# A change to a kernel

A Trainium2 kernel in Tile. Each change is traced through the code before it is run; then its result is given, and at the end why.

## The inputs

From the reference program:

~~~python
D_MODEL = 1024
BATCH = 1
SEQ = 256
DEPTH = 2
DEC_BATCH = 1
DEC_SEQ = 1024
PAST_LEN = 256
GRID_W = 64
N_MIXERS = 2
MIX_WIDTH = D_MODEL
DA_HEADS = 8
DA_DH = 64
DA_DV = 2 * DA_DH
DA_IN = 2 * DA_HEADS * 2 * DA_DH + DA_HEADS * DA_DV + MIX_WIDTH
MLA_HEADS = 8
MLA_Q_LORA = 384
MLA_KV_LORA = 256
MLA_NOPE = 128
MLA_ROPE = 64
MLA_DV = 128
MLA_IN = MLA_Q_LORA + MLA_KV_LORA + MLA_ROPE + MIX_WIDTH
ROPE_THETA = 10000.0
NORM_EPS = 1e-6
Q_BLOCK = 128
kernel_name = 'diffmla_prefix_diffusion_step'
F32 = jnp.float32
_drawn_inputs = setup_inputs
def setup_inputs(seed: int = 0) -> dict:
    key = jax.random.key(seed)
    ks = iter(jax.random.split(key, 32))
    n_diff = (DEPTH + 1) // 2
    n_mla = DEPTH // 2
    def nrm(shape, scale=1.0):
        return jax.random.normal(next(ks), shape, F32) * scale
    def gain(shape):
        return 1.0 + nrm(shape, 0.05)
    return {
        'x_prompt': nrm((BATCH, SEQ, D_MODEL)),
        'x_sample': nrm((DEC_BATCH, DEC_SEQ, D_MODEL)),
        'cache_diff_k': nrm((DEC_BATCH, n_diff, PAST_LEN, DA_HEADS, 2, DA_DH)),
        'cache_diff_v': nrm((DEC_BATCH, n_diff, PAST_LEN, DA_HEADS, DA_DV)),
        'cache_mla_ckv': nrm((DEC_BATCH, n_mla, PAST_LEN, MLA_KV_LORA)),
        'cache_mla_kpe': nrm((DEC_BATCH, n_mla, PAST_LEN, MLA_ROPE)),
        'c': nrm((DEC_BATCH, D_MODEL)),
        'c_ctx': nrm((D_MODEL,)),
        'w_ada': nrm((DEPTH, D_MODEL, 3 * D_MODEL), 0.5 * D_MODEL ** -0.5),
        'b_ada': nrm((DEPTH, 3 * D_MODEL), 0.01),
        'g_pre': gain((DEPTH, D_MODEL)),
        'g_post': gain((DEPTH, D_MODEL)),
        'w_out': nrm((DEPTH, MIX_WIDTH, D_MODEL), MIX_WIDTH ** -0.5),
        'da_w_in': nrm((n_diff, D_MODEL, DA_IN), D_MODEL ** -0.5),
        'da_lam_q1': nrm((n_diff, DA_DH), 0.1),
        'da_lam_k1': nrm((n_diff, DA_DH), 0.1),
        'da_lam_q2': nrm((n_diff, DA_DH), 0.1),
        'da_lam_k2': nrm((n_diff, DA_DH), 0.1),
        'da_g_sub': gain((n_diff, DA_DV)),
        'mla_w_in': nrm((n_mla, D_MODEL, MLA_IN), D_MODEL ** -0.5),
        'mla_g_qa': gain((n_mla, MLA_Q_LORA)),
        'mla_w_qb': nrm((n_mla, MLA_Q_LORA, MLA_HEADS * (MLA_NOPE + MLA_ROPE)), MLA_Q_LORA ** -0.5),
        'mla_g_kva': gain((n_mla, MLA_KV_LORA)),
        'mla_w_kvb': nrm((n_mla, MLA_KV_LORA, MLA_HEADS * (MLA_NOPE + MLA_DV)), MLA_KV_LORA ** -0.5),
    }
def setup_inputs(seed=0):
    import zlib
    import numpy as np
    out = dict(_drawn_inputs(seed))
    spreads = {}
    factors = {'cache_mla_kpe': 3.976,
     'b_ada': 2.78,
     'g_post': 2.84,
     'da_lam_q1': 200.0,
     'da_lam_k1': 2.86,
     'da_lam_q2': 2.905,
     'da_g_sub': 4.059,
     'mla_g_qa': 8.0}
    for name, (base, spread) in spreads.items():
        noise = np.random.default_rng([zlib.crc32(name.encode()), seed]).standard_normal(out[name].shape)
        drawn = base * np.exp(spread * noise) if base else spread * noise
        out[name] = __import__('jax').numpy.asarray(drawn.astype(out[name].dtype))
    for name, factor in factors.items():
        out[name] = (out[name] * factor).astype(out[name].dtype)
    return out
~~~

## The kernel

This version passes the check below. Parts that the changes do not touch are left out, as marked.

~~~python
from contextlib import ExitStack
import concourse.bass as bass
import concourse.tile as tile
from concourse import mybir
from concourse.masks import make_identity
from concourse._compat import with_exitstack
F32 = mybir.dt.float32
F32R = mybir.dt.float32r
BF16 = mybir.dt.bfloat16
AF = mybir.ActivationFunctionType
ALU = mybir.AluOpType
AX = mybir.AxisListType
PSUM = bass.MemoryType.PSUM
DRAM = bass.MemoryType.DRAM
P = 128
D = 1024
KC = 8
H = 8
EPS = 1e-6
NPAIR = 5
CTXP = 4
class Ctx:
    pass
class Feeder:
    def __init__(self, gen):
        self.gen = gen
        self.done = 0.0
    def to(self, ns):
        while self.done < ns:
            v = next(self.gen, None)
            if v is None:
                return
            self.done += v
class Later:
    def __init__(self, every):
        self.every = every
        self.n = 0
        self.queue = []
    def add(self, gen, delay, key=None):
        self.queue.append((self.n + delay, gen, key))
    def tick(self):
        self.n += 1
        if self.n % self.every == 0 and self.queue and self.queue[0][0] <= self.n:
            self.step()
    def step(self):
        if next(self.queue[0][1], self) is self:
            self.queue.pop(0)
            return False
        return True
    def finish(self, key):
        while any(k == key for _, _, k in self.queue):
            self.step()
def drain(gen):
    for _ in gen:
        pass
def f32(ap):
    return ap.bitcast(F32)
class K:
    P1 = "v0 k0 q0 k1 q1 k2 q2 k3 q3"
    P2 = "v1 a0 a1 v2 g0 a2 v3 a3 g1 a4 g2 a5 y3"
    DA, DB, DC = "kpqv", "kpqkkpp", "pvvv"
    QO, QE, KS, VS = (3, 3, 6, 7), (2, 4, 7, 11), (3, 5, 6, 6), (6, 7, 8, 9, 10, 10, 12)
    AS, PS = (2, 2, 3, 3, 4, 4, 5, 5, 5, 6, 7, 7), (0, 1, 2, 3, 4, 5, 7, 10, 12, 13, 15)
    HD, HE = 28, 3
    HL = (1, 2, 3, 5, 6, 7)
    AC = 480.0
    DP, DT = 1, 3
    ORDER = (0, 1, CTXP, 2, 3)
    FEV, FOD, FX = (0.4, 0.4, 0.6, 1.0, 2.0, 0.4), (0.1, 0.1, 0.2, 0.3, 0.3, 0.1), (0.0, 0.0, 1.0, 1.6, 0.5, 0.6)
    def __init__(self, tc, I, O):
        self.tc = tc
        self.LO = [tc.nc.gpsimd, tc.nc.vector]
        self.nc = tc.nc
        self.I = I
        self.O = O
        self.n = 0
    def t(self, pool, shape, tag, dt=F32, bufs=None):
        self.n += 1
        kw = {} if bufs is None else {"bufs": bufs}
        return pool.tile(list(shape), dt, tag=tag, name=f"{tag}_{self.n}", **kw)
    @staticmethod
    def x_pair(pr, lat, ctx):
        rows = lat[0, pr * 256:(pr + 1) * 256] if pr < CTXP else ctx[0]
        return rows.rearrange("(t p) n -> p t n", p=P)
    def constants(self, cp, tmp, ps):
        nc, I = self.nc, self.I
# ... lines 87 to 96 left out
        self.mhalf = self.t(cp, [P, 2], "mhalf")
        nc.gpsimd.memset(self.mhalf, -0.5)
        pt = self.t(ps, [P, 512], "pj")
        nc.tensor.transpose(pt[:, 0:96], rb, self.ident[:96, :96])
# ... lines 101 to 111 left out
    def lam_consts(self, cp, tmp, xp):
        nc, I = self.nc, self.I
# ... lines 114 to 128 left out
        cl = self.t(cp, [P, 1], "lamcl")
        nc.vector.tensor_scalar(out=cl, in0=mx, scalar1=0.0, scalar2=40.0, op0=ALU.max, op1=ALU.min)
        self.negl = self.t(cp, [P, 2], "negl")
        nc.vector.memset(self.negl[:, 1:2], 0.0)
        nc.vector.tensor_scalar(out=self.negl[:, 0:1], in0=cl, scalar1=-1.0, scalar2=0.0, op0=ALU.mult, op1=ALU.add)
        gs = self.t(tmp, [P, 1], "gsub")
        nc.scalar.dma_start(gs, I["da_g_sub"][0].unsqueeze(1))
        self.gsub = self.t(cp, [P, 1], "gsub4")
        nc.vector.tensor_scalar(out=self.gsub, in0=gs, scalar1=0.4, scalar2=0.0, op0=ALU.mult, op1=ALU.add)
    def ada_cond(self, pool):
        nc = self.nc
        self.cond4 = self.t(pool, [P, KC, 4], "cond4", F32R)
        nc.vector.tensor_copy(self.cond4[:, :, 0:2], self.silc)
        nc.vector.tensor_tensor(out=self.cond4[:, :, 2:4], in0=self.silc, in1=f32(self.cond4[:, :, 0:2]),
                                op=ALU.subtract)
        self.bias1 = self.t(pool, [P, 6, KC], "bias1")
        nc.vector.tensor_copy(self.bias1, self.cols[:, 6:12, :])
        for l in range(2):
            nc.vector.tensor_scalar(out=self.bias1[:, 3 * l + 1, :], in0=self.cols[:, 7 + 3 * l, :], scalar1=1.0,
                                    scalar2=1.0, op0=ALU.add, op1=ALU.mult)
    def ada_item(self, l, ch, pj, pool, mtag, mw=512):
        W = self.I["w_ada"][l].rearrange("(kc p) n -> p kc n", p=P)
        def gen(ws):
            pt = self.t(pj(), [P, 512], "pj")
            for k, w in enumerate(ws):
                for j in range(2):
                    self.nc.tensor.matmul(pt[0:4, :], self.cond4[:, k, :], w[j], start=(k + j == 0),
                                          stop=(k == KC - 1 and j == 1))
                yield self.AC
                if k == 4:
                    yield None
            ms = []
            for o in range(0, 512, mw):
                ms.append(self.t(pool(), [4, mw], mtag, bufs=2 if mw < 512 else None))
                self.nc.vector.tensor_copy(ms[-1], pt[0:4, o:o + mw])
            yield 300
            self.ada_columns(l, ch, ms, pj(), "pj")
            yield 300
        return lambda: self.weights(W, [(ch * 512, 512)], kb=1, lo_engs=[self.nc.vector, self.nc.vector, self.nc.gpsimd]), gen
    @staticmethod
    def chain(items):
        ws = items[0][0]()
        for i, (_, gen) in enumerate(items):
            nxt = None
            for v in gen(ws):
                if v is None:
                    if i + 1 < len(items):
                        nxt = items[i + 1][0]()
                else:
                    yield v
            ws = nxt
    def ada_columns(self, l, ch, ms, ps, pstag):
        nc = self.nc
        pc = self.t(ps, [P, 512], pstag)
        nr = ms[0].shape[0]
        for b in range(4):
            nb = 4 // len(ms)
            nc.tensor.transpose(pc[:, nr * b:nr * b + nr], ms[b // nb][:, b % nb * P:(b % nb + 1) * P],
                                self.ident[0:nr, 0:nr])
        sec, k0 = ch // 2, 4 * (ch % 2)
        o = self.ada[l][:, sec, k0:k0 + 4, :]
        br = lambda v: v.unsqueeze(2).to_broadcast([P, 4, 2])
        pv = pc[:, 0:4 * nr].rearrange("p (k c) -> p k c", c=nr)
        nc.vector.tensor_tensor(out=o, in0=pv[:, :, 0:2], in1=br(self.bias1[:, 3 * l + sec, k0:k0 + 4]), op=ALU.add)
# ... lines 193 to 197 left out
    def rstd(self, pool, ss, n, width=1, tag="rs"):
        nc = self.nc
        v = self.t(pool, [P, width], tag + "v")
        nc.gpsimd.tensor_scalar(out=v, in0=ss, scalar1=1.0 / n, scalar2=EPS, op0=ALU.mult, op1=ALU.add)
        r = self.t(pool, [P, width], tag)
        nc.gpsimd.tensor_tensor(out=r, in0=v, in1=self.mhalf[:, 0:width], op=ALU.pow)
        return r
    def norm_pair(self, xs, pool, sp):
# ... lines 206 to 215 left out
        for i, pieces in enumerate(xs):
            for x in pieces:
                nc.vector.tensor_scalar(out=x, in0=x, scalar1=r[:, i:i + 1], scalar2=None, op0=ALU.mult)
    def big_pair(self, groups, pr):
        g = pr // 2
        if g not in groups:
            groups[g] = [self.t(self.big, [P, KC, 512 if g < 2 else 256], f"h{x}{g}", F32R, bufs=1) for x in "hl"]
        o = pr % 2 * 256
        return [v[:, :, o:o + 256] for v in groups[g]]
# ... lines 225 to 263 left out
    def mm3(self, out, a, b, first, last):
        nc = self.nc
        nc.tensor.matmul(out, a[0], b[0], start=first, stop=False)
        nc.tensor.matmul(out, a[0], b[1], start=False, stop=False)
        nc.tensor.matmul(out, a[1], b[0], start=False, stop=last)
    def rope_inplace(self, pool, x, t0, g, eng, bufs=1):
        nc = self.nc
        nt = x.shape[1]
# ... lines 272 to 275 left out
        eng.tensor_tensor(out=b[:, 0], in0=x2, in1=sin, op=ALU.mult)
        eng.tensor_tensor(out=b[:, 1], in0=x1, in1=sin, op=ALU.mult)
        eng.tensor_tensor(out=x1, in0=x1, in1=cos, op=ALU.mult)
        eng.tensor_tensor(out=x2, in0=x2, in1=cos, op=ALU.mult)
        eng.tensor_tensor(out=x1, in0=x1, in1=b[:, 0], op=ALU.subtract)
        eng.tensor_tensor(out=x2, in0=x2, in1=b[:, 1], op=ALU.add)
# ... lines 282 to 295 left out
    def flush(self):
        while self.rest:
            self.rest.pop(0)()
    def l0_qk_item(self, kind, hp):
        nc, I, c = self.nc, self.I, self.c
        W = I["da_w_in"][0].rearrange("(kc p) n -> p kc n", p=P)
        dst = (self.qsd if kind == "q" else self.ksd)[hp]
        rot = nc.gpsimd if kind == "q" else nc.vector
        def put(src, x, t0, n, copy):
            hi = self.t(c.rp, [P, 512], "hi", F32R, bufs=4)[:, 0:n]
            lo = self.t(c.rp, [P, 512], "lo", F32R, bufs=4)[:, 0:n]
            copy(hi, src)
            nc.vector.tensor_tensor(out=lo, in0=src, in1=f32(hi), op=ALU.subtract)
            for j, v in ((0, hi), (1, lo)):
                nc.sync.dma_start(dst[2 * j + x][:, t0:t0 + n], f32(v))
        def turn(raw, t0):
            pt = self.t(c.pj, [P, 2, 2, P], "pj")
            for x in range(2):
                for t in range(2):
                    nc.tensor.transpose(pt[:, x, t, :], raw[:, t, x * P:(x + 1) * P], self.ident)
            for x in range(2):
                put(pt[:, x].rearrange("p t k -> p (t k)"), x, t0, 256, nc.scalar.copy)
        def gen(ws):
            if kind == "k":
                cr = self.t(c.stg, [P, 2, 256], "s")
# ... lines 321 to 384 left out
    def l0_tok_item(self, kind, hp, each=None):
        nc, I, c = self.nc, self.I, self.c
        W = I["da_w_in"][0].rearrange("(kc p) n -> p kc n", p=P)
        stage = lambda dt=F32: self.t(c.stg, [P, 2, 256], "s", dt)
        def put(src, slot):
            hi, lo = stage(F32R), stage(F32R)
            nc.scalar.copy(hi, src)
            nc.vector.tensor_tensor(out=lo, in0=src, in1=f32(hi), op=ALU.subtract)
            for o, v in zip(self.vd[hp], (hi, lo)):
                nc.sync.dma_start(o[:, slot:slot + 2, :], f32(v))
        def gen(ws):
            for pr in range(NPAIR):
                if kind == "v" and pr == 1:
                    cr = stage()
                    nc.sync.dma_start(cr, I["cache_diff_v"][0, 0, :, 2 * hp:2 * hp + 2].rearrange(
                        "(t p) h d -> p t (h d)", p=P))
                    put(cr, 8)
                ps = self.t(c.pj, [P, 2, 256], "pj")
                hh, hl = self.hT[pr]
                for i in range(2):
                    for k in range(KC):
                        self.mm3(ps[:, i, :], (hh[:, k, i * P:(i + 1) * P], hl[:, k, i * P:(i + 1) * P]), ws[k],
                                 k == 0, k == KC - 1)
                        if k < KC - 1 or i == 0:
                            yield 360
                        if k == 5:
                            self.flush()
                if kind == "v":
                    put(ps, 2 * pr if pr < CTXP else 10)
                    if pr == CTXP:
                        raw = stage()
                        nc.scalar.copy(raw, ps)
                        nc.sync.dma_start(self.O["dv"][0, 0, :, 2 * hp:2 * hp + 2].rearrange(
                            "(t p) h d -> p t (h d)", p=P), raw)
                else:
                    g = stage()
                    nc.scalar.activation(g, ps, AF.Tanh, scale=0.5)
                    nc.vector.scalar_tensor_tensor(out=g, in0=g, scalar=1.0, in1=ps, op0=ALU.add, op1=ALU.mult)
                    nc.sync.dma_start(self.gdram[pr].rearrange("(t p) n -> p t n", p=P)[:, :, hp * 256:(hp + 1) * 256],
                                      g)
                if each:
                    each(pr)
                yield 360
                if pr == 3:
                    yield None
        return lambda: self.weights(W, [((2048 if kind == "v" else 3072) + hp * 256, 256)]), gen
    def l0_load_k(self, h):
        nc, c = self.nc, self.c
        r = h % 2 * 64
        kl = [self.t(c.kst, [P, 1536], "kl", F32R, bufs=4) for _ in range(2)]
        for cc in range(2):
            for b in range(4):
                nc.sync.dma_start(f32(kl[cc])[32 * b:32 * b + 32],
                                  self.ksd[h // 2][b][r + 32 * cc:r + 32 * cc + 32, :])
        return kl
    def l0_load_v(self, h):
        nc, c = self.nc, self.c
        o = h % 2 * P
        v = [self.t(c.vp, [P, 12, P], f"v{x}", F32R) for x in "hl"]
        for t, src in zip(v, self.vd[h // 2]):
            nc.sync.dma_start(f32(t), src[:, :, o:o + P])
        return v
    def l0_load_q(self, h, pr):
        nc, c = self.nc, self.c
        r = h % 2 * 64
        q = self.t(c.qp, [P, 2, 2, 256], "q", F32R)
        for o in range(2):
            for b in range(4):
                src = self.qsd[h // 2][b ^ 2 * o][r:r + 64, pr * 256:(pr + 1) * 256]
                nc.sync.dma_start(f32(q)[32 * b:32 * b + 32, :, o, :], src.rearrange("(c d) t -> d c t", c=2))
        return q
    def l0_scores(self, u, q, ks):
        nc, c = self.nc, self.c
        kl = ks
        if u.pr == CTXP:
            S = self.t(c.sp, [P, 4, 256], "S")
# ... lines 461 to 486 left out
        u.zA = self.t(c.st, [P, 2], "zA")
        st = lambda cc, o: q[:, cc, o, u.i * P:(u.i + 1) * P]
        A = []
        for cc in range(2):
            S = self.t(c.sp, [P, 1024], "S")
# ... lines 492 to 512 left out
    def l0_weigh(self, u):
        nc, c = self.nc, self.c
        Z = u.Z
        if u.pr == CTXP:
            rz = self.t(c.st, [P, 4], "rzx", bufs=2)
            nc.vector.reciprocal(rz, Z)
            cf = self.t(c.st, [P, 2], "cfx")
            nc.vector.scalar_tensor_tensor(out=cf, in0=Z[:, 0:4:2], scalar=self.neglam, in1=rz[:, 1:4:2],
                                           op0=ALU.mult, op1=ALU.mult)
            for i in range(2):
                w = u.es[:, (2 * i + 1) * 256:(2 * i + 2) * 256]
                nc.vector.scalar_tensor_tensor(out=w, in0=w, scalar=cf[:, i:i + 1],
                                               in1=u.es[:, 2 * i * 256:(2 * i + 1) * 256], op0=ALU.mult, op1=ALU.add)
            u.rz = [rz[:, 0:1], rz[:, 2:3]]
            return
        nc.vector.tensor_tensor(out=Z, in0=Z, in1=u.zA, op=ALU.add)
        rz = self.t(c.st, [P, 2], "rz", bufs=6)
        nc.vector.reciprocal(rz, Z)
        cf = self.t(c.st, [P, 1], "cf")
        nc.vector.scalar_tensor_tensor(out=cf, in0=Z[:, 0:1], scalar=self.neglam, in1=rz[:, 1:2],
                                       op0=ALU.mult, op1=ALU.mult)
        e0, w = u.es
        for c0, cn in u.groups:
            sl = slice(c0 * P, (c0 + cn) * P)
            nc.vector.scalar_tensor_tensor(out=w[:, sl], in0=w[:, sl], scalar=cf, in1=e0[:, sl],
                                           op0=ALU.mult, op1=ALU.add)
        u.rz = [rz[:, 0:1]]
        u.e = w
    def l0_turn_ctx(self, u):
        nc, c = self.nc, self.c
        u.pth, u.ptl = ([self.t(c.pt, [P, 2, 256], f"pt{x}2", F32R)] for x in "hl")
        tp = self.t(c.tp, [P, 2, 256], "pj")
        for i in range(2):
            for j in range(2):
                o = (2 * i + 1) * 256 + j * P
                nc.tensor.transpose(tp[:, j, i * P:(i + 1) * P], u.es[:, o:o + P], self.ident)
        nc.scalar.copy(u.pth[0], tp)
        nc.vector.tensor_tensor(out=u.ptl[0], in0=tp, in1=f32(u.pth[0]), op=ALU.subtract)
    def p_transpose(self, u):
        nc, c = self.nc, self.c
        for g, (c0, cn) in enumerate(u.groups):
            tp = self.t(c.tp, [P, 4, P], c.ttag)
            for j in range(cn):
                nc.tensor.transpose(tp[:, j, :], u.e[:, (c0 + j) * P:(c0 + j + 1) * P], self.ident)
            hi = u.pth[g][:, 0:cn, u.i * P:(u.i + 1) * P]
            nc.scalar.copy(hi, tp[:, 0:cn, :])
            nc.vector.tensor_tensor(out=u.ptl[g][:, 0:cn, u.i * P:(u.i + 1) * P], in0=tp[:, 0:cn, :], in1=f32(hi),
                                    op=ALU.subtract)
            yield
    def l0_values(self, u, rz, vh, vl, feed):
        nc, c = self.nc, self.c
        h, pr = u.h, u.pr
        lat = pr < CTXP
        nch = 10 if lat else 2
        pv = self.t(c.tp, [P, 512], "pj")
# ... lines 568 to 585 left out
        for i in range(2):
            f = self.t(c.st, [P, 1], "of")
            nc.gpsimd.tensor_tensor(out=f, in0=r[:, i:i + 1], in1=rz[i], op=ALU.mult)
            nc.gpsimd.tensor_scalar(out=y[:, i, :], in0=y[:, i, :], scalar1=f, scalar2=None, op0=ALU.mult)
        nc.sync.dma_start(self.ydram[pr].rearrange("(t p) n -> p t n", p=P)[:, :, h * P:(h + 1) * P], y)
    def units(self):
        units = []
        for h in range(H):
            for pr in range(NPAIR):
                nch = 10 if pr < CTXP else 2
                groups = [(g, min(4, nch - g)) for g in range(0, nch, 4)]
                for i in range(2):
                    u = Ctx()
                    u.h, u.pr, u.i, u.groups = h, pr, i, groups
                    units.append(u)
        return units
    def l0_units(self):
        units = []
        for h in range(H):
            for pr in self.ORDER:
                for i in range(2 if pr < CTXP else 1):
                    u = Ctx()
                    u.h, u.pr, u.i, u.groups = h, pr, i, [(0, 4), (4, 4), (8, 2)]
                    u.first = len(units) % 9 == 0
                    units.append(u)
        return units
    def pt_tiles(self, u, prev):
        c = self.c
        if u.i == 0:
            u.pth = [self.t(c.pt, [P, 4 if i < 2 else 2, 256], f"pth{i}", F32R) for i in range(len(u.groups))]
            u.ptl = [self.t(c.pt, [P, 4 if i < 2 else 2, 256], f"ptl{i}", F32R) for i in range(len(u.groups))]
        else:
            u.pth, u.ptl = prev.pth, prev.ptl
    def y_chunk(self, pr, kk, late=None):
        nc, c = self.nc, self.c
        if late:
            y, g = (self.t(late, [P, 2, 256], "xt", bufs=3) for j in range(2))
        else:
            yg = self.t(c.kst, [P, 2, 2, 256], "kl", bufs=4)
            y, g = yg[:, 0], yg[:, 1]
        for o, src in ((y, self.ydram), (g, self.gdram)):
            nc.sync.dma_start(o, src[pr].rearrange("(t p) n -> p t n", p=P)[:, :, kk * 256:(kk + 1) * 256])
        nc.gpsimd.tensor_tensor(out=y, in0=y, in1=g, op=ALU.mult)
        yield 1
        if pr not in self.yT:
            self.yT[pr] = self.big_pair(self.yG, pr)
        hh, hl = self.yT[pr]
        pt = self.t(c.pj, [P, 2, 256], "pj")
        for j in range(2):
            for i in range(2):
                nc.tensor.transpose(pt[:, j, i * P:(i + 1) * P], y[:, i, j * P:(j + 1) * P], self.ident)
        nc.scalar.activation(hh[:, 2 * kk:2 * kk + 2, :], pt, AF.Copy, scale=self.gsub)
        nc.vector.scalar_tensor_tensor(out=hl[:, 2 * kk:2 * kk + 2, :], in0=pt, scalar=self.gsub,
                                       in1=f32(hh[:, 2 * kk:2 * kk + 2, :]), op0=ALU.mult, op1=ALU.subtract)
        yield 440
    def gate_y_item(self, hp):
        self.gated = -1
        def each(pr):
            self.gated = pr
        load, gate = self.l0_tok_item("g", hp, each)
        def gen(ws):
            gs = [self.y_chunk(pr, kk) for pr in range(NPAIR) for kk in range(3)]
            at = [34 + 4 * n for n in range(6)] + [64 + 2 * n for n in range(6)] + [99] * 5
            def step(n):
                if n < len(gs):
                    next(gs[n])
                return next(gs[n - 1]) if 1 <= n < len(gs) + 1 else 0
            n = cnt = 0
            for v in gate(ws):
                if v is not None:
                    cnt += 1
                    if cnt >= at[n]:
                        v += step(n)
                        n += 1
                yield v
            for n in range(n, len(gs) + 1):
                yield step(n)
        return load, gen
    def l0_heads(self, start):
        c = self.c
        self.yT, self.yG, self.rest = {}, {}, []
        mods = [(0, 4), (0, 5)] + [(1, j) for j in range(4)]
        def item(x):
            k, j = x[0], int(x[1])
            if k in "qk":
                return self.l0_qk_item(k, j), 32 * 693 + 16 * 360 + (880 if k == "k" else 0)
            if k == "a":
                return self.ada_item(*mods[j], lambda: c.pj, lambda: c.stg, "s"), KC * self.AC + 600
            if k == "y":
                return self.gate_y_item(j), 80 * 360 + 15 * 440
            return self.l0_tok_item(k, j), 80 * 360
        p1, p2 = ([item(x) for x in w.split()] for w in (self.P1, self.P2))
        T1, T2 = (sum(t for _, t in w) for w in (p1, p2))
        feeder = Feeder(self.chain([it for it, _ in p1 + p2]))
        PROJ = 80 * 360.0
        start(0, None)
        for pr in range(1, NPAIR):
            start(pr, lambda kk: feeder.to(PROJ / 5 * (pr - 1) + (kk + 2) * PROJ / 40 - 1))
        feeder.to(PROJ - 1)
        yield
        feeder.to(T1 - 1)
        units = self.l0_units()
        qs = {}
        ks, vs = {0: self.l0_load_k(0)}, {}
        def load_q(n):
            if n < len(units) and units[n].i == 0:
                u = units[n]
                qs[u.h, u.pr] = self.l0_load_q(u.h, u.pr)
        for n in range(3):
            load_q(n)
        vs[0] = self.l0_load_v(0)
        yield
        def scores(n):
            if n >= len(units):
                return iter(())
            u = units[n]
            return self.l0_scores(u, qs[u.h, u.pr], ks[u.h])
        base, acc, total = T1, [0.0], [T2]
        weight = 4 * sum(self.FEV) + 4 * sum(self.FOD) + sum(self.FX)
        def feed(w):
            acc[0] += w
            feeder.to(base + min(1.0, acc[0] / (8 * weight)) * total[0])
        feeder.to(base + 2000)
        drain(scores(0))
        feeder.to(base + 8000)
        drain(scores(1))
        self.l0_weigh(units[0])
        feeder.to(base + 12000)
        base, total[0] = base + 12000, T2 - 12000
        post, yc, ylist = iter(()), None, list(range(NPAIR))
        for n, u in enumerate(units):
            h, j = u.h, n % 9
            f = self.FX if u.pr == CTXP else self.FOD if u.i else self.FEV
            if j == 0 and h:
                vs[h] = self.l0_load_v(h)
            if j == 2 and h + 1 < H:
                ks[h + 1] = self.l0_load_k(h + 1)
            load_q(n + 3)
            sc = scores(n + 2)
            if u.pr < CTXP:
                self.pt_tiles(u, units[n - 1])
                turns = self.p_transpose(u)
                next(sc, None)
                for w in f[:2]:
                    next(turns)
                    feed(w)
                    next(sc, None)
                drain(turns)
            else:
                self.l0_turn_ctx(u)
                for w in f[:2]:
                    next(sc, None)
                    feed(w)
            feed(f[2])
            drain(sc)
            if n + 1 < len(units):
                self.l0_weigh(units[n + 1])
            drain(post)
            post = iter(())
            feed(f[3])
            if u.i or u.pr == CTXP:
                rz = u.rz * 1 if u.pr == CTXP else units[n - 1].rz + u.rz
                post = self.l0_values(u, rz, *vs[h], lambda: feed(f[4]))
                next(post)
            else:
                feed(f[4])
            if yc:
                drain(yc)
                yc = None
            if h == H - 1 and j >= 6 and ylist[0] < CTXP and self.gated >= min(CTXP, ylist[0] // 2 * 2 + 1):
                if ylist[0] < 2 or j == 8:
                    yc = self.y_chunk(ylist.pop(0), 3)
                    next(yc)
            feed(f[5])
        feeder.to(base + total[0] + 1e6)
        drain(post)
        if yc:
            drain(yc)
        self.ylate = ylist
    def gp_rows(self, pool, l, cond, ps, pstag):
        nc = self.nc
        gp = self.t(pool, [P, D], f"gp{cond if l else 0}")
        for half in range(2):
            pt = self.t(ps, [P, 4, P], pstag)
            for j in range(4):
                nc.tensor.transpose(pt[:, j, :], self.ada[l][:, 2, 4 * half + j, cond:cond + 1].to_broadcast([P, P]),
                                    self.ident)
            nc.scalar.copy(gp[:, half * 512:(half + 1) * 512], pt.rearrange("p a b -> p (a b)"))
        return gp
    def out_items(self, l, yT, zp, pool, sp, pj, gps, after):
        nc = self.nc
        W = self.I["w_out"][l].rearrange("(kc p) n -> p kc n", p=P)
        zs, sss = {}, {}
        def item(n):
            def gen(ws):
                for pr in range(NPAIR):
                    gp = gps.get(1 if pr == CTXP else 0)
                    if n == 0:
                        zs[pr] = self.t(zp, [P, 2, 768], f"z{pr}")
                        sss[pr] = self.t(zp, [P, 4, 2], f"zss{pr}")
                    ss = sss[pr]
                    yh, yl = yT[pr]
                    for tiles in [(0,), (1,)] if l and n == 3 and pr == NPAIR - 1 else [(0, 1)]:
                        ps = self.t(pj, [P, 2, 256], "pj")
                        for i in tiles:
                            for k in range(KC):
                                self.mm3(ps[:, i, :], (yh[:, k, i * P:(i + 1) * P], yl[:, k, i * P:(i + 1) * P]),
                                         ws[k], k == 0, k == KC - 1)
                                yield 1
                        for i in tiles:
                            nc.scalar.activation(self.t(pool, [P, D], "junk", BF16)[:, 0:256], ps[:, i, :], AF.Square,
                                                 accum_out=ss[:, n, i:i + 1])
                        zn = zs[pr][:, :, n * 256:(n + 1) * 256] if n < 3 else None
                        if n < 3 and gp is None:
                            nc.scalar.copy(zn, ps)
                        elif n < 3:
                            nc.vector.tensor_tensor(
                                out=zn, in0=ps, op=ALU.mult,
                                in1=gp[:, n * 256:(n + 1) * 256].unsqueeze(1).to_broadcast([P, 2, 256]))
                        if n == 2:
                            for j in (1, 2):
                                nc.gpsimd.tensor_tensor(out=ss[:, 0, :], in0=ss[:, 0, :], in1=ss[:, j, :], op=ALU.add)
                            nc.gpsimd.tensor_scalar(out=ss[:, 0, :], in0=ss[:, 0, :], scalar1=1.0 / D,
                                                    scalar2=EPS, op0=ALU.mult, op1=ALU.add)
                        after(n, pr, tiles, (zs[pr], ps, ss, gp))
                    if pr == 3:
                        yield None
            return lambda: self.weights(W, [(n * 256, 256)], lo_engs=self.LO), gen
        return [item(n) for n in range(4)]
    def residual(self, zz, tiles, x0, xt, gp, pool, sp):
        nc = self.nc
# ... lines 817 to 821 left out
        r = self.t(sp, [P, 2], "rs")[:, 0:hi - lo]
        nc.gpsimd.tensor_tensor(out=r, in0=v, in1=self.mhalf[:, 0:hi - lo], op=ALU.pow)
        for i in tiles:
            ri = r[:, i - lo:i - lo + 1]
            tmp = self.t(pool, [P, 256], "ztmp")
            nc.vector.scalar_tensor_tensor(out=tmp, in0=ps[:, i, :], scalar=ri, in1=gp[:, 768:1024],
                                           op0=ALU.mult, op1=ALU.mult)
            nc.gpsimd.tensor_tensor(out=xt[:, i, :], in0=xt[:, i, :], in1=tmp, op=ALU.add)
            if scaled is None:
                nc.vector.scalar_tensor_tensor(out=z[:, i, :], in0=z[:, i, :], scalar=ri, in1=gp[:, 0:768],
                                               op0=ALU.mult, op1=ALU.mult)
                nc.gpsimd.tensor_tensor(out=z[:, i, :], in0=z[:, i, :], in1=x0[i], op=ALU.add)
            else:
                nc.vector.scalar_tensor_tensor(out=z[:, i, :], in0=z[:, i, :], scalar=ri, in1=x0[i],
                                               op0=ALU.mult, op1=ALU.add)
    def l1_tok_item(self, cols, pj, evac, before):
        W = self.I["mla_w_in"][0].rearrange("(kc p) n -> p kc n", p=P)
        tot = sum(w for _, w in cols)
        def gen(ws):
            for pr in range(NPAIR):
                before(pr)
                ps = self.t(pj, [P, 2, 256], "pj")
                hh, hl = self.hT[pr]
                for i in range(2):
                    for k in range(KC):
                        self.mm3(ps[:, i, 0:tot], (hh[:, k, i * P:(i + 1) * P], hl[:, k, i * P:(i + 1) * P]), ws[k],
                                 k == 0, k == KC - 1)
                        yield 1
                evac(pr, ps)
                if pr == 3:
                    yield None
        return lambda: self.weights(W, cols, lo_engs=self.LO), gen
    def split_T(self, ps, pstag, srcs, out, nb):
        nc = self.nc
        for b0 in range(0, nb, 2):
            bn = min(2, nb - b0)
            pt = self.t(ps, [P, 2, 256], pstag)
            for b in range(bn):
                for i, src in enumerate(srcs):
                    nc.tensor.transpose(pt[:, b, i * P:(i + 1) * P], src[:, (b0 + b) * P:(b0 + b + 1) * P], self.ident)
            hi = out[:, 0, b0:b0 + bn, :]
            nc.scalar.copy(hi, pt[:, 0:bn, :])
            nc.vector.tensor_tensor(out=out[:, 1, b0:b0 + bn, :], in0=pt[:, 0:bn, :], in1=f32(hi), op=ALU.subtract)
            yield
    def row_norm(self, x, n, grow, sp, pool, tag, w):
        nc = self.nc
        ss = self.t(sp, [P, 1], "ss")
        junk = self.t(pool, [P, w], tag, BF16)
        nc.scalar.activation(junk[:, 0:n], x, AF.Square, accum_out=ss)
        r = self.rstd(sp, ss, n)
        nc.vector.scalar_tensor_tensor(out=x, in0=x, scalar=r, in1=grow, op0=ALU.mult, op1=ALU.mult)
    def l1_items(self, c1, c2, later, switch):
        nc, I, O = self.nc, self.I, self.O
# ... lines 875 to 879 left out
        def ev_kva(pr, ps):
            raw = self.t(c1.pool, [P, 2, 256], "kva", bufs=2)
            nc.scalar.copy(raw, ps)
            for i in range(2):
                self.row_norm(raw[:, i, :], 256, gk, c1.sp, c1.pool, "junk", D)
            if pr == CTXP:
                nc.sync.dma_start(O["ckv"][0, 0].rearrange("(t p) n -> p t n", p=P), raw)
            later.add(self.split_T(tp, "tp", [raw[:, 0, :], raw[:, 1, :]], m.cT[pr if pr < CTXP else 5], 2), 12)
            if pr == CTXP:
                cc = self.t(c1.pool, [P, 2, 256], "kva", bufs=2)
                nc.sync.dma_start(cc, I["cache_mla_ckv"][0, 0].rearrange("(t p) n -> p t n", p=P))
                later.add(self.split_T(tp, "tp", [cc[:, 0, :], cc[:, 1, :]], m.cT[4], 2), 12)
        def second():
            m.qaT = [self.t(c2.mp, [P, 2, 3, 256], f"qaT{p}", F32R) for p in range(NPAIR)]
            c2.gq = self.t(c2.pool, [P, 384], "gq")
            nc.sync.dma_start(c2.gq, I["mla_g_qa"][0].partition_broadcast(P))
            c2.qa = [self.t(c2.pool, [P, 2, 384], f"qa{p}") for p in range(NPAIR)]
# ... lines 897 to 900 left out
            def store():
                pt = self.t(tp, [P, 2, 256], "tp")
                for o in range(2):
                    for i in range(2):
                        nc.tensor.transpose(pt[:, o, i * P:(i + 1) * P].bitcast(F32R),
                                            ks[:, i, o:o + 2, :].rearrange("p a d -> p (a d)"), self.identr)
                nc.scalar.copy(m.kpA[:, slot * P:(slot + 2) * P], pt[:, 0, :])
                nc.vector.tensor_copy(m.kpB[:, slot * P:(slot + 2) * P], pt[:, 1, :])
                yield
# ... lines 910 to 926 left out
        def ev_q1(pr, ps):
            qa = c2.qa[pr]
            nc.scalar.copy(qa[:, :, 0:256], ps)
            for i in range(2):
                self.row_norm(qa[:, i, :], 384, c2.gq, c2.sp, c2.pool, "rjunk", 384)
            later.add(self.split_T(tp, "tp", [qa[:, 0, :], qa[:, 1, :]], m.qaT[pr], 3), 12)
        W = I["mla_w_in"][0].rearrange("(kc p) n -> p kc n", p=P)
        def gate_item(h):
            def gen(ws):
                yield None
                for s in range(0, NPAIR, 2):
                    n = min(2, NPAIR - s)
                    ps = self.t(pj, [P, 2, 256], "pj")
                    hh, hl = self.hG[s // 2]
                    for k in range(KC):
                        self.mm3(ps[:, 0:n, :].rearrange("p a b -> p (a b)"), ws[k], (hh[:, k, :], hl[:, k, :]),
                                 k == 0, k == KC - 1)
                        for _ in range(n):
                            yield 1
                    g = self.t(c2.pool, [P, 2, 256], "gT", bufs=3)[:, 0:n, :]
                    gh = self.t(c2.pool, [P, 2, 256], "gTh")[:, 0:n, :]
                    nc.scalar.activation(g, ps[:, 0:n, :], AF.Tanh, scale=0.5)
                    nc.scalar.activation(gh, ps[:, 0:n, :], AF.Copy, scale=0.5)
                    nc.vector.scalar_tensor_tensor(out=g, in0=g, scalar=1.0, in1=gh, op0=ALU.add, op1=ALU.mult)
                    for j in range(n):
                        nc.sync.dma_start(self.gTd[h][s + j], g[:, j, :])
# ... lines 953 to 956 left out
    def l1_ps(self, kind):
        c = self.c
        if kind in self.pd:
            return self.t(c.tp, [P, 2, 256], "tp")
        return self.t(c.pj, [P, 2, 256], "pj")
    def l1_kn(self, h, out):
        nc, c, m, I = self.nc, self.c, self.m, self.I
# ... lines 964 to 982 left out
        nc, c, m, I = self.nc, self.c, self.m, self.I
# ... lines 984 to 1000 left out
        nc, c, m, I = self.nc, self.c, self.m, self.I
# ... lines 1002 to 1020 left out
        nc, c, m, I = self.nc, self.c, self.m, self.I
# ... lines 1022 to 1026 left out
        def finish(pr, qss):
            o = self.t(c.qp, [P, 4, 256], f"qpe{pr}", F32R)
            res.append(o)
            for i in range(2):
                pt = self.t(c.tp, [P, 4, P], "tp")
                for j in range(4):
                    nc.tensor.transpose(pt[:, j, :].bitcast(F32R), qss[i][:, j].rearrange("p a d -> p (a d)"),
                                        self.identr)
                (nc.scalar.copy if i else nc.vector.tensor_copy)(o[:, :, i * P:(i + 1) * P], pt)
# ... lines 1036 to 1055 left out
    def l1_scores(self, u, kn, qn, qpe):
# ... lines 1057 to 1068 left out
        Z = self.t(c.st, [P, 2], "Z")
        def seg(o, a, n):
            b = k0 + a
            nc.tensor.matmul(o, qh, kn[:, 0, a:a + n], start=True, stop=False)
            nc.tensor.matmul(o, qh, kn[:, 1, a:a + n], start=False, stop=False)
            nc.tensor.matmul(o, ql, kn[:, 0, a:a + n], start=False, stop=False)
            nc.tensor.matmul(o, qp, m.kpA[:, b:b + n], start=False, stop=False)
            nc.tensor.matmul(o, qp, m.kpB[:, b:b + n], start=False, stop=True)
        if lat:
            S = self.t(c.sp, [P, 1024], "S")
# ... lines 1079 to 1113 left out
    def l1_gen(self, kind, h):
        return {"k": self.l1_kn, "q": self.l1_qn, "v": self.l1_v, "p": self.l1_qpe}[kind](h, self.out)
    def l1_first(self):
        self.gens, self.out = {}, {}
        for kind in self.DA:
            self.gens[kind, 0] = self.l1_gen(kind, 0)
            next(self.gens[kind, 0])
    def l1_heads(self):
# ... lines 1122 to 1124 left out
        def go(kind, h):
            key = kind, h
            if key not in gens:
                if kind == "a":
                    load, gen = self.ada_item(1, h, lambda: self.c.pj, lambda: self.c.rp, "qraw", 256)
                    gens[key] = gen(load())
                    return
                gens[key] = self.l1_gen(kind, h)
            return next(gens[key], None)
        def scores(n):
            if n < len(units):
                u = units[n]
                self.l1_scores(u, out["k", u.h], out["q", u.h], out["p", u.h - u.h % 4])
        fills = {n: [] for n in range(len(units) + 2)}
        def at(h, j, *items):
            fills[10 * h + j] += items
        at(0, 0, ("p", 0), ("v", 0), ("q", 0), ("v", 0))
# ... lines 1142 to 1156 left out
        for it in self.DB:
            go(it, 0)
        scores(0)
        for it in self.DC:
# ... lines 1161 to 1167 left out
            def feed():
                cnt[0] += 1
                while todo and (cnt[0] > 3 or len(todo) * 4 > (4 - cnt[0]) * full):
                    go(*todo.pop(0))
# ... lines 1172 to 1187 left out
    def yT_alloc(self, pool, pr):
        self.yT[pr] = [self.t(pool, [P, KC, 256], f"yT{j}_{pr}", F32R) for j in range(2)]
    def yT_load(self, pr, h0, h1):
        nc = self.nc
        hi, lo = self.yT[pr]
        for h in range(h0, h1):
            st = self.t(self.ysp, [P, 256], "yst")
            nc.sync.dma_start(st, self.yTd[h][pr])
            nc.scalar.copy(hi[:, h, :], st)
            nc.gpsimd.tensor_tensor(out=lo[:, h, :], in0=st, in1=f32(hi[:, h, :]), op=ALU.subtract)
    def run(self, ctx):
        tc, nc = self.tc, self.nc
        c = self.c = Ctx()
        pool = lambda st, name, bufs=1, **kw: st.enter_context(
            tc.tile_pool(name=name, bufs=bufs, reuse_waits="tile", **kw))
        cp = pool(ctx, "const")
        dp = ctx.enter_context(tc.tile_pool(name="dram", bufs=1, space=DRAM))
# ... lines 1205 to 1217 left out
        with ExitStack() as s1:
# ... lines 1219 to 1226 left out
            W = self.I["w_ada"][0].rearrange("(kc p) n -> p kc n", p=P)
            chunks, xs = {}, {}
            def load_x(pr):
                xs[pr] = [self.t(xp, [P, D], "x", bufs=6) for _ in range(2)]
                for i, x in enumerate(xs[pr]):
                    nc.sync.dma_start(x, self.x_pair(pr, self.I["x_sample"], self.I["x_prompt"])[:, i, :])
            def load_ada(ch):
                chunks[ch] = [self.t(ap, [P, 4, 512], "ast") for _ in range(2)]
                for j, st in enumerate(chunks[ch]):
                    nc.sync.dma_start(st, W[:, 4 * j:4 * j + 4, ch * 512:(ch + 1) * 512])
            def early(pr):
                pieces = [[x] for x in xs[pr]]
                self.norm_pair(pieces, xp, sp)
                hgen[pr] = self.norm_pair_to_hT(pieces, 0, pr, big, xp, ps, "xt")
# ... lines 1241 to 1263 left out
            def start(pr, feed):
                if pr + 1 < NPAIR and pr + 1 not in xs:
                    load_x(pr + 1)
                if pr not in hgen:
                    early(pr)
                for kk in hgen[pr]:
                    if feed:
                        feed(kk)
# ... lines 1272 to 1307 left out
        def x_pair(pr, zz, gp):
            x0 = [self.t(yp, [P, 768], "x0", bufs=3) for _ in range(2)]
            xt = self.t(yp, [P, 2, 256], "xt", bufs=3)
            x = self.x_pair(pr, self.I["x_sample"], self.I["x_prompt"])
            for i in range(2):
                nc.sync.dma_start(x0[i], x[:, i, 0:768])
            nc.sync.dma_start(xt, x[:, :, 768:1024])
            self.residual(zz, (0, 1), x0, xt, gp, yp, sp)
            for o, src in zip(self.x1d[pr], (zz[0], xt)):
                nc.sync.dma_start(o, src)
            xs[pr] = [[zz[0][:, i, :], xt[:, i, :]] for i in range(2)]
            self.norm_pair(xs[pr], yp, sp)
        later = Later(self.HE)
        def after(n, pr, tiles, zz):
            if n == 0 and pr < len(self.ylate):
                later.add(self.y_chunk(self.ylate[pr], 3, yp), 4, ("y", self.ylate[pr]))
            if n == 0 and pr < CTXP:
                later.finish(("y", pr + 1))
            if n == 3:
                if pr == CTXP:
                    later.finish(("h", 1))
                    gp = self.gp_rows(zp, 0, 1, ps, "xt")
                x_pair(pr, zz, gp if pr == CTXP else gps[0])
                later.add(self.norm_pair_to_hT(xs.pop(pr), 1, pr, big, yp, ps, "xt"), self.HD, ("h", pr))
# ... lines 1332 to 1334 left out
        def switch():
            while later.queue:
                later.step()
            s1.pop_all().close()
            c2.mp = pool(smla, "qaT", side="right")
            c2.pool = pool(s1, "l1p")
            c2.sp = pool(s1, "sp3", 4)
        for _ in self.chain(its + self.l1_items(c1, c2, later, switch)):
# ... lines 1343 to 1350 left out
        def preload():
            smla.close()
            yt = pool(syt, "yt", side="right")
            self.ysp = pool(syt, "ys", 4, side="right")
            for pr in range(3):
                self.yT_alloc(yt, pr)
                self.yT_load(pr, 0, H - 1)
# ... lines 1358 to 1400 left out
_INS = ['x_prompt', 'x_sample', 'cache_diff_k', 'cache_diff_v', 'cache_mla_ckv', 'cache_mla_kpe',
# ... lines 1402 to 1404 left out
_OUTS = [('xc', (1, 256, 1024)), ('xl', (1, 1024, 1024)), ('dk', (1, 1, 256, 8, 2, 64)), ('dv', (1, 1, 256, 8, 128)),
         ('ckv', (1, 1, 256, 256)), ('kpe', (1, 1, 256, 64))]
@with_exitstack
def kernel_body(ctx: ExitStack, tc: tile.TileContext, ins, outs):
    k = K(tc, ins, outs)
    k.run(ctx)
    return k
def rope_table():
    import numpy as np
    t = np.arange(1024)
    inv = np.float32(10000.0) ** (-np.arange(16, dtype=np.float32) / np.float32(16))
    row = (t // 64).astype(np.float32)
    col = (t % 64).astype(np.float32)
    ang = np.concatenate([row[:, None] * inv, col[:, None] * inv], axis=-1).astype(np.float32)
    tab = np.stack([np.cos(ang), np.sin(ang)]).astype(np.float32)
    return np.ascontiguousarray(tab.reshape(2, 8, 128, 32).transpose(2, 0, 1, 3))
def host_tables():
    import numpy as np
    tab = rope_table()
    tr = tab.transpose(1, 3, 2, 0).reshape(2, 32, 1024)
    return {"rope": tab, "ropeT": np.ascontiguousarray(np.tile(tr, (1, 4, 1)).transpose(1, 0, 2))}
def kernel(**inputs):
# ... lines 1427 to 1434 left out
    for name, a in arrays.items():
        ins[name] = nc.dram_tensor(f"in_{name}_dram", a.shape, mybir.dt.from_np(a.dtype), kind="ExternalInput").ap()
    for i, (n, shape) in enumerate(_OUTS):
        outs[n] = nc.dram_tensor(f"out_{i}_dram", shape, F32, kind="ExternalOutput").ap()
# ... lines 1439 to 1443 left out
~~~

## The check

Each version is built for the chip and then run in the instruction-level simulator with its race detector on. The run must end, and the outputs must be finite and agree with the reference within bounds. A version can fail by a data race, a semaphore race, a deadlock, NaN or inf, wrong values, a read of memory that it has not written, or a refusal by the build. The simulator fills memory that was never written with NaN and refuses most reads of bytes that still belong to an earlier tile. Tile gives a tile its slot at its first write; tiles of one tag take their slots in the order in which the code first writes them, while other ready work may be reordered; a deadlock over slots is found when the kernel is built.

## Change 1, to the kernel above

~~~diff
--- before.py
+++ after.py
@@ -57,7 +57,8 @@
     return ap.bitcast(F32)
 class K:
     P1 = "v0 k0 q0 k1 q1 k2 q2 k3 q3"
-    P2 = "v1 a0 a1 v2 g0 a2 v3 a3 g1 a4 g2 a5 y3"
+    P2 = "v1 a0 a1 v2 g0 v3 g1 g2 y3"
+    YA = (2, 3, 4, 5)
     DA, DB, DC = "kpqv", "kpqkkpp", "pvvv"
     QO, QE, KS, VS = (3, 3, 6, 7), (2, 4, 7, 11), (3, 5, 6, 6), (6, 7, 8, 9, 10, 10, 12)
     AS, PS = (2, 2, 3, 3, 4, 4, 5, 5, 5, 6, 7, 7), (0, 1, 2, 3, 4, 5, 7, 10, 12, 13, 15)
@@ -532,10 +533,8 @@
         nc.vector.scalar_tensor_tensor(out=cf, in0=Z[:, 0:1], scalar=self.neglam, in1=rz[:, 1:2],
                                        op0=ALU.mult, op1=ALU.mult)
         e0, w = u.es
-        for c0, cn in u.groups:
-            sl = slice(c0 * P, (c0 + cn) * P)
-            nc.vector.scalar_tensor_tensor(out=w[:, sl], in0=w[:, sl], scalar=cf, in1=e0[:, sl],
-                                           op0=ALU.mult, op1=ALU.add)
+        for eng, sl in ((nc.vector, slice(0, 512)), (nc.gpsimd, slice(512, 1280))):
+            eng.scalar_tensor_tensor(out=w[:, sl], in0=w[:, sl], scalar=cf, in1=e0[:, sl], op0=ALU.mult, op1=ALU.add)
         u.rz = [rz[:, 0:1]]
         u.e = w
     def l0_turn_ctx(self, u):
@@ -625,7 +624,7 @@
             y, g = yg[:, 0], yg[:, 1]
         for o, src in ((y, self.ydram), (g, self.gdram)):
             nc.sync.dma_start(o, src[pr].rearrange("(t p) n -> p t n", p=P)[:, :, kk * 256:(kk + 1) * 256])
-        nc.gpsimd.tensor_tensor(out=y, in0=y, in1=g, op=ALU.mult)
+        (nc.vector if late else nc.gpsimd).tensor_tensor(out=y, in0=y, in1=g, op=ALU.mult)
         yield 1
         if pr not in self.yT:
             self.yT[pr] = self.big_pair(self.yG, pr)
@@ -638,25 +637,24 @@
         nc.vector.scalar_tensor_tensor(out=hl[:, 2 * kk:2 * kk + 2, :], in0=pt, scalar=self.gsub,
                                        in1=f32(hh[:, 2 * kk:2 * kk + 2, :]), op0=ALU.mult, op1=ALU.subtract)
         yield 440
-    def gate_y_item(self, hp):
+    def gate_y_item(self, hp, more):
         self.gated = -1
         def each(pr):
             self.gated = pr
         load, gate = self.l0_tok_item("g", hp, each)
         def gen(ws):
             gs = [self.y_chunk(pr, kk) for pr in range(NPAIR) for kk in range(3)]
-            at = [34 + 4 * n for n in range(6)] + [64 + 2 * n for n in range(6)] + [99] * 5
+            at = [34 + 4 * n for n in range(6)] + [66 + 3 * n for n in range(6)] + [84 + 4 * n for n in range(4)]
             def step(n):
                 if n < len(gs):
                     next(gs[n])
                 return next(gs[n - 1]) if 1 <= n < len(gs) + 1 else 0
             n = cnt = 0
-            for v in gate(ws):
-                if v is not None:
-                    cnt += 1
-                    if cnt >= at[n]:
-                        v += step(n)
-                        n += 1
+            for v in self.chain([(lambda: ws, gate)] + more):
+                cnt += 1
+                if n <= len(gs) and cnt >= at[n]:
+                    v += step(n)
+                    n += 1
                 yield v
             for n in range(n, len(gs) + 1):
                 yield step(n)
@@ -672,7 +670,8 @@
             if k == "a":
                 return self.ada_item(*mods[j], lambda: c.pj, lambda: c.stg, "s"), KC * self.AC + 600
             if k == "y":
-                return self.gate_y_item(j), 80 * 360 + 15 * 440
+                more = [item(f"a{n}") for n in self.YA]
+                return self.gate_y_item(j, [it for it, _ in more]), 80 * 360 + 15 * 440 + sum(t for _, t in more)
             return self.l0_tok_item(k, j), 80 * 360
         p1, p2 = ([item(x) for x in w.split()] for w in (self.P1, self.P2))
         T1, T2 = (sum(t for _, t in w) for w in (p1, p2))
@@ -712,7 +711,7 @@
         self.l0_weigh(units[0])
         feeder.to(base + 12000)
         base, total[0] = base + 12000, T2 - 12000
-        post, yc, ylist = iter(()), None, list(range(NPAIR))
+        post, yc, ylist = iter(()), None, [0, 1, CTXP, 2, 3]
         for n, u in enumerate(units):
             h, j = u.h, n % 9
             f = self.FX if u.pr == CTXP else self.FOD if u.i else self.FEV
@@ -752,8 +751,8 @@
             if yc:
                 drain(yc)
                 yc = None
-            if h == H - 1 and j >= 6 and ylist[0] < CTXP and self.gated >= min(CTXP, ylist[0] // 2 * 2 + 1):
-                if ylist[0] < 2 or j == 8:
+            if h == H - 1 and j >= 4 and self.gated >= min(CTXP, ylist[0] // 2 * 2 + 1):
+                if j >= (4, 5, 8, 9, 7)[ylist[0]]:
                     yc = self.y_chunk(ylist.pop(0), 3)
                     next(yc)
             feed(f[5])
~~~

### Trace

**Step 1. The hunks.**
- `P2` drops a2 to a5. `YA` names them. Feeder order changes.
- `l0_weigh`: three vector ops over columns 0:512, 512:1024 and 1024:1280 of `w` become one vector op (0:512) and one GpSimd op (512:1280).
- `y_chunk`: a late chunk multiplies on VectorE. Tiles are `xt` (late) or `kl` (bufs=4), and PSUM `pj`.
- `gate_y_item`: takes `more`, chains gate and ada items, and has new trip points `at`.
- `item`: builds `more` and adds its time.
- `ylist` becomes [0, 1, 4, 2, 3], with new thresholds on `j`.

**Step 2. Generators.** `more = [item(f"a{n}") for n in self.YA]` gives a2 to a5, mods (1,0) to (1,3). The inner `self.chain([(lambda: ws, gate)] + more)` calls the lambda and gets the weights already loaded. At the gate's `yield None` (pr 3) it loads a2; at each ada item's None (k == 4) it loads the next; for the last, `i + 1 < len(items)` is false. The chain swallows None, so `cnt += 1` and `v += step(n)` always see numbers. y3 is last in the outer chain, so the outer chain needs no None from it. a0 and a1 still cover (0,4) and (0,5), used by `gp_rows(…, 0, …)`. `feeder.to(base + total[0] + 1e6)` finishes the layer-1 items before layer 1.

**Step 3. Is `at` overrun?** It has 6 + 6 + 4 = 16 entries, and the guard `n <= len(gs)` stops at n = 15. The gate yields 16 per pair, 80 in all. Each ada item yields 8 + 2 = 10, so cnt reaches 120. The last trip, n = 15 at cnt 96, gives `next(gs[14])` and n becomes 16; the tail loop is range(16, 16), empty.

**Step 4. Reuse of hT slots by yT.** `big_pair` tags `h{x}{g}` have bufs=1, so a yT group must follow the gate's last read of that hT group.
- Group 0 is taken in step(1) at cnt 38; the gate leaves pair 1 at 32.
- Group 1 is taken in step(7) at cnt 69; pair 3 ends at 64.
- Group 2 is taken in step(13) at cnt 88; the gate ends at 80.
The ada items read `cond4`, not hT. These hold.

**Step 5. Are y rows written before the early chunks read them?** T2 = 3·28800 + 2·4440 + 3·28800 + (35400 + 4·4440) = 234840, as before. y3 now starts at 181680. cnt 34 is near 193920, a share (193920 − 12000)/222840 = 0.816, or 6.53 heads. Chunks kk 0 to 2 read heads 0 to 5; head 5's last `post` is drained in the first unit of head 6. g0 to g2 precede y3. The DRAM reads follow their writes in program order, and they are pool tiles that Tile tracks.

**Step 6. The `kl` slots.** Formerly cnt 34 fell near share 0.896, 7.17 heads, with only ks[7] live. Now it falls in head 6. Unit weights sum to 27.3 per head and 0.53·27.3 = 14.5, in unit j = 4. At j = 2, `ks[h + 1] = self.l0_load_k(h + 1)` has claimed two of four slots; ks[6] holds the other two until the scores of its unit j = 8, emitted at j = 6. So chunk 0's DMA waits for those scores. Is there a cycle?

Chunk 0's transposes are emitted in step(1), about 15.9, in j = 5. Later `pj` tiles must follow its `pt`. On the printed lines, scores of j = 8 need `S` slots, freed by activations of j = 7, and q. The gate's open `ps` for pair 2 began at cnt 33, before this `pt`. The CTX unit's `pv` is created by `next(post)` at j = 4, also earlier. A further question is whether j = 7's or j = 8's `es` slot needs a transpose tile (`c.ttag`) written after chunk 0's `pt`. The `es` buffer counts, `c.ttag`'s value and whether `c.tp` is `c.pj` are left out. With three units of `es` the path is free: j = 7 follows j = 4, already turned. With fewer and one shared tag a cycle would be possible. Other ready work may be reordered past the waiting DMA and transposes, so no cycle follows from printed lines. After j = 8's scores, two slots free and chunks alternate through them.

**Step 7. Open `pj` during ada.** `pt` of an ada item stays open for 8 yields while about two chunks take `pj` tiles. The gate's `ps` already stays open for 15 yields with several chunks nested inside. Each chunk releases its tile by its own copies, so no extra simultaneous tile is required. `ms` uses `s`, which a chunk does not touch.

**Step 8. The split weigh.** VectorE covers 0:512 and GpSimd 512:1280, disjoint and together all ten blocks. All operands (`w`, `e0`, `cf`) are SBUF fp32, so the PSUM ban on GpSimd is not met. `cf` is written by VectorE and read by GpSimd, a dependency Tile orders. Transposes of groups 1 and 2 now depend on the GpSimd write. CTX units return earlier, so 1280 columns always exist here. Is `scalar_tensor_tensor` legal on GpSimd? Printed GpSimd uses include `tensor_tensor` and `tensor_scalar` with a pointer scalar. The Trainium skill's GPSIMD page calls the cores flexible elementwise engines and does not say that this form is refused. This remains a build risk without a line for a refusal.

**Step 9. Final chunks kk = 3.** `ORDER` gives j 0-1 pair 0, 2-3 pair 1, 4 CTX, 5-6 pair 2, 7-8 pair 3. Their y rows of head 7 are emitted by `drain(post)` at j = 2, 4, 5, 7 and after the loop. Thresholds: pair 0 at 4, pair 1 at 5, CTX at 7, pair 2 at 8, pair 3 at 9 (never). Each runs after its drain. `gated` needs 1, 1, 4, 3; gate pair 4 ends near (181680 + 28800 + ~4400), 7.28 heads, before j = 7. One pop per unit leaves `ylist` = [3], so `ylist[0]` never fails.

**Step 10. Late list.** `self.ylate` = [3]. At n = 0, pr 0, it adds chunk 3. At pr 2, `later.finish(("y", pr + 1))` finishes key 3 before pair 3's matmuls. At pr 3 key 4 is absent and the loop ends at once; yT[4] was completed in head 7. The late multiply on VectorE has two SBUF inputs starting at partition 0, legal and in one quadrant.

**Step 11. Forecast.** Indices, coverage and the order of DRAM and hT accesses close. The riskiest new access is the early `kl` allocation in head 6; it is expected to be released by j = 8's scores, which the printed order lets proceed without the chunk. Second is the GpSimd `scalar_tensor_tensor`. Neither reaches a failure on the printed lines, so a pass is the likelier outcome, with a slot deadlock as the main alternative.

Verdict before the run: it passes the check (chance of passing: 69 in 100).

### Result

The version was refused by the build.

~~~text
ValueError: I-3238: Engine Pool is invalid for TensorScalarPtr instruction. Must be DVE. A scalar_tensor_tensor runs only on the Vector engine (DVE), and the compiler refuses the program. Use nc.vector.scalar_tensor_tensor
  line 1288, in run: drain(heads)
  line 54, in drain: for _ in gen:
  line 711, in l0_heads: self.l0_weigh(units[0])
  line 537, in l0_weigh: eng.scalar_tensor_tensor(out=w[:, sl], in0=w[:, sl], scalar=cf, in1=e0[:, sl], op0=ALU.mult, op1=ALU.add)
~~~

## Trying a fix

Step 8 left this open as its build risk: the message says Pool is invalid for TensorScalarPtr, reached at line 537 through `l0_weigh(units[0])`. The repair has to give GpSimd columns 512:1280 in forms it already runs here: `tensor_scalar` with a pointer scalar, then `tensor_tensor`.

~~~diff
--- before.py
+++ after.py
@@ -534,6 +534,8 @@
                                        op0=ALU.mult, op1=ALU.mult)
         e0, w = u.es
-        for eng, sl in ((nc.vector, slice(0, 512)), (nc.gpsimd, slice(512, 1280))):
-            eng.scalar_tensor_tensor(out=w[:, sl], in0=w[:, sl], scalar=cf, in1=e0[:, sl], op0=ALU.mult, op1=ALU.add)
+        nc.vector.scalar_tensor_tensor(out=w[:, 0:512], in0=w[:, 0:512], scalar=cf, in1=e0[:, 0:512],
+                                       op0=ALU.mult, op1=ALU.add)
+        nc.gpsimd.tensor_scalar(out=w[:, 512:1280], in0=w[:, 512:1280], scalar1=cf, scalar2=None, op0=ALU.mult)
+        nc.gpsimd.tensor_tensor(out=w[:, 512:1280], in0=w[:, 512:1280], in1=e0[:, 512:1280], op=ALU.add)
         u.rz = [rz[:, 0:1]]
         u.e = w
~~~

The GpSimd half becomes the two instruction forms that `l0_values` and `y_chunk` already issue there, with the same product and sum, no new tile, and Tile ordering both after `cf` and before the transposes. The refusal came at the first unit, so it could hide a later fault: the `kl` slots claimed by chunks in head 6 remain the main risk, as a slot deadlock. A pass is somewhat likelier. Chance of passing: 70 in 100.

The patched version deadlocked.

~~~text
DeadlockException: Deadlock detected!
Tile kl_2208_10504 (needed by I-10505, InstDMACopy from kernel.py::628) is waiting for a slot of tag 'kl' of pool 'kst' (bufs=4); all of that tag's slots are held by kl_1917_9082, kl_1918_9083, kl_2142_10174, kl_2143_10175.
Tile vh_2343_11094 (needed by I-11096, InstDMACopy from kernel.py::446) is waiting for a slot of tag 'vh' of pool 'vp' (bufs=1); all of that tag's slots are held by vh_2093_9932.
Tile vl_2344_11095 (needed by I-11097, InstDMACopy from kernel.py::446) is waiting for a slot of tag 'vl' of pool 'vp' (bufs=1); all of that tag's slots are held by vl_2094_9933.
Tile wh_2321_11048 (needed by I-11052, InstTensorCopy from kernel.py::261) is waiting for a slot of tag 'wh' of pool 'w' (bufs=5); all of that tag's slots are held by wh_2060_9775, wh_2063_9781, wh_2066_9787, wh_2069_9793, wh_2318_11042.
[cut]
~~~

### A second try, on top of the first

The first fault is gone: the build passes the split weigh and shows the deadlock that it hid, the one step 6 left open. The chunk tile `kl_2208` of line 628 waits while two pairs of head keys hold all four `kl` slots. By the order of emission these are ks[6] and ks[7], loaded at j = 2 of head 6. Moving y3 earlier put `at[0]` = 34 near 6.53 heads, but ks[6] is read last by the scores of unit 62, emitted at n = 60. The chunk's `pj` transposes come before those scores; likely later `pj` tiles, and through them the `es` slots, close the cycle. A chunk must therefore follow the drained scores of unit 62. More slots would rest on unprinted space, so the trips move and a flag enforces the order.

~~~diff
--- before.py
+++ after.py
@@ -641,5 +641,5 @@
         yield 440
     def gate_y_item(self, hp, more):
-        self.gated = -1
+        self.gated, self.spare = -1, False
         def each(pr):
             self.gated = pr
@@ -647,5 +647,5 @@
         def gen(ws):
             gs = [self.y_chunk(pr, kk) for pr in range(NPAIR) for kk in range(3)]
-            at = [34 + 4 * n for n in range(6)] + [66 + 3 * n for n in range(6)] + [84 + 4 * n for n in range(4)]
+            at = [60 + 3 * n for n in range(16)]
             def step(n):
                 if n < len(gs):
@@ -655,5 +655,5 @@
             for v in self.chain([(lambda: ws, gate)] + more):
                 cnt += 1
-                if n <= len(gs) and cnt >= at[n]:
+                if self.spare and n <= len(gs) and cnt >= at[n]:
                     v += step(n)
                     n += 1
@@ -740,4 +740,5 @@
             feed(f[2])
             drain(sc)
+            self.spare = n >= 60
             if n + 1 < len(units):
                 self.l0_weigh(units[n + 1])
~~~

Every chunk now claims `kl` after the last reader of ks[6] is emitted, so its wait looks only backward. Group 1 is written from cnt 81 and group 2 from cnt 99, after the gate's reads end at 64 and 80; the last trip is at 105 of 120. The risk left is head 7, where a final chunk and an early one share two `kl` slots until ks[7] is released, beside open `pj` tiles. That order should resolve. Chance of passing: 77 in 100.

The patched version passed the check.

The run confirms the split weigh and the later chunks; the patched version was not run on a chip. The patch cures both faults. It moves the first chunk later within head 6, from unit j = 4 to unit j = 7, and gives up Pool's single fused instruction. The flag and the new `at` were not tested apart; 60 alone falls near 6.87 heads, past the scores. The `es` link is a guess at left-out lines. Only ks[7] is loaded "at j = 2 of head 6"; ks[6] is loaded in head 5. "Its wait looks only backward" is false in head 7: `next(gs[n])` precedes `next(gs[n - 1])`, which can free its slot. Another place to mend is the `kl` count, if space allows.

## Why change 1 failed

The rule on the refusal comes from the build's message: the fused form belongs to the Vector engine alone, whatever the shapes, data or schedule. Before the change, the weighing ran wholly on `nc.vector`.

The second rule concerns slots: a tile must not wait for a reader emitted after it when that reader's own path can need a tile of a tag the waiting work takes first. Before the change, the first early chunk came near 7.17 heads, where one pair of keys left two `kl` slots free.

On a chip. The build refuses this version, so no program exists and nothing reaches a chip.

The trace in hindsight. Step 8 stopped at the right line and asked whether `scalar_tensor_tensor` is legal on GpSimd. It then let not having found a refusing sentence stand as near permission, although the refusal is certain on every schedule.

The printed code pointed the other way. Every printed `scalar_tensor_tensor` before the change is on `nc.vector`. `residual` computes `tmp` with `nc.vector.scalar_tensor_tensor` and hands only the add to `nc.gpsimd.tensor_tensor`. `l0_values` gives Pool `tensor_scalar` with a `[P, 1]` scalar. Those are evidence for two other forms, not for the fused one.

Step 8 also misstates the GPSIMD page: the Trainium skill's GPSIMD page calls the engine flexible but the wrong choice for ordinary elementwise arithmetic.

Step 6 found the four held slots and named the path that could close a cycle, then dismissed it because other ready work may be reordered. Reordering does not help where tiles of one tag are first written in code order. Its "With three units of `es` the path is free" checks only the `es` slots: the scores of j = 8 also take a `pj` tile (`mid`, in the left-out lines), and chunk 0's `pt` at 15.9 is emitted at the first feed of j = 5, before it. Step 11's "which the printed order lets proceed without the chunk" was therefore not settled by printed lines, and the first try's run met a deadlock on that tag. The counts that place the chunk in head 6, in steps 5 and 6, hold. The patched version builds with the chunks placed after those scores, so it does not vindicate the early placement.

To carry over. When a change moves an instruction from `nc.vector` to `nc.gpsimd`, settle that this exact instruction form is legal on Pool: `tensor_scalar` and `tensor_tensor` being accepted there says nothing for the fused `scalar_tensor_tensor`, which is Vector only. When a change moves a tile's first write earlier, check that the readers holding its slots are already emitted; reordering does not excuse a wait on a later one when that reader's own path can need a tile of a tag the waiting work takes first.
